# A change to a kernel

A Trainium2 kernel in Tile for eight cores. Each change is traced through the code before it is run; then its result is given, and at the end why.

## The inputs

From the reference program:

~~~python
D_MODEL = 1024
BATCH = 1
SEQ = 2048
DEPTH = 1
N_META = 16
BLOCK = 128
PAD = BLOCK - N_META
HEAD_DIM = 64
SB_HEADS = 8
SB_WIDTH = SB_HEADS * HEAD_DIM
SWA_Q_HEADS = 16
SWA_KV_HEADS = 2
SWA_GROUP = SWA_Q_HEADS // SWA_KV_HEADS
SWA_WIDTH = SWA_Q_HEADS * HEAD_DIM
SWA_KV_WIDTH = SWA_KV_HEADS * HEAD_DIM
WINDOW = 128
ROPE_THETA = 10000.0
RMS_EPS = 1e-6
SPLITS = (SB_WIDTH, SB_WIDTH, SB_WIDTH, SWA_WIDTH, SWA_KV_WIDTH, SWA_KV_WIDTH, SB_WIDTH, SWA_WIDTH, D_MODEL, D_MODEL)
IN_COLS = sum(SPLITS)
kernel_name = "hybrid_stickbreak_swa_sink_gated"
_drawn_inputs = setup_float32
def setup_float32(seed: int = 0) -> dict:
    key = jax.random.key(0)
    ks = jax.random.split(key, 10)
    f32 = jnp.float32
    x = jax.random.normal(ks[0], (BATCH, SEQ, D_MODEL), f32)
    meta_tokens = jax.random.normal(ks[1], (N_META, D_MODEL), f32)
    norm_gain = 1.0 + 0.02 * jax.random.normal(ks[2], (DEPTH, D_MODEL), f32)
    w_in = jax.random.normal(ks[3], (DEPTH, D_MODEL, IN_COLS), f32) * D_MODEL ** -0.5
    w_branch_sb = jax.random.normal(ks[4], (DEPTH, SB_WIDTH, D_MODEL), f32) * SB_WIDTH ** -0.5
    w_branch_swa = jax.random.normal(ks[5], (DEPTH, SWA_WIDTH, D_MODEL), f32) * SWA_WIDTH ** -0.5
    w_out = jax.random.normal(ks[6], (DEPTH, D_MODEL, D_MODEL), f32) * D_MODEL ** -0.5
    attn_sinks = jax.random.normal(ks[7], (DEPTH, SWA_Q_HEADS), f32)
    final_norm_gain = 1.0 + 0.02 * jax.random.normal(ks[8], (D_MODEL,), f32)
    return {"x": x, "meta_tokens": meta_tokens, "norm_gain": norm_gain, "w_in": w_in,
            "w_branch_sb": w_branch_sb, "w_branch_swa": w_branch_swa, "w_out": w_out,
            "attn_sinks": attn_sinks, "final_norm_gain": final_norm_gain}
def setup_float32(seed=0):
    import zlib
    import numpy as np
    out = dict(_drawn_inputs(seed))
    spreads = {}
    factors = {'meta_tokens': 4.942, 'norm_gain': 8.0, 'attn_sinks': 8.0, 'final_norm_gain': 3.0}
    for name, (base, spread) in spreads.items():
        noise = np.random.default_rng([zlib.crc32(name.encode()), seed]).standard_normal(out[name].shape)
        drawn = base * np.exp(spread * noise) if base else spread * noise
        out[name] = __import__('jax').numpy.asarray(drawn.astype(out[name].dtype))
    for name, factor in factors.items():
        out[name] = (out[name] * factor).astype(out[name].dtype)
    return out
def setup_inputs():
    return {k: jnp.asarray(v).astype(jnp.bfloat16) for k, v in setup_float32(0).items()}
~~~

## The kernel

This version passes the check below. Parts that the changes do not touch are left out, as marked.

~~~python
import numpy as np
import concourse.bass as bass
import concourse.tile as tile
from concourse import mybir
DT = mybir.dt
ALU = mybir.AluOpType
ACT = mybir.ActivationFunctionType
F32, BF16, F16 = DT.float32, DT.bfloat16, DT.float16
GROUPS = [list(range(8))]
NB = 16
T = 2176
PAD = 112
NEG = -1.0e30
O_SBQ, O_SBK, O_SBV, O_SWQ, O_SWK, O_SWV, O_SBZ, O_SWZ, O_GSB, O_GSW = (
    0, 512, 1024, 1536, 2560, 2688, 2816, 3328, 4352, 5376)
def input_shard_spec():
    return {"attn_sinks": (None, ("core_a", "core_b", "hbm"))}
def _tables():
    half = 32
    inv = 10000.0 ** (-np.arange(half, dtype=np.float64) / half)
    pos = np.arange(T, dtype=np.float64) - PAD
    ang = inv[:, None] * pos[None, :]
# ... lines 23 to 39 left out
_PRIO = dict(
# ... lines 41 to 116 left out
_PEN = 14
_ENG = dict(
# ... lines 119 to 154 left out
    at = {e: 0.0 for e in engines}
    at.update(X=0.0, ACT=1.1, DVE=1.6)
# ... lines 157 to 212 left out
def kernel(tc, ins, outs):
# ... lines 214 to 224 left out
    groups = [(14, 2), (12, 2), (10, 2), (8, 2), (6, 2), (4, 2), (2, 2), (0, 2)]
# ... lines 226 to 228 left out
    for q in qs:
        R = 128 // q
# ... lines 231 to 234 left out
    d_pack = nc.inline_tensor(np.concatenate(parts, 1), name="c_pack")
    pid = nc.sync.partition_id()
    from contextlib import ExitStack
    es = ExitStack()
    with es:
        cst = es.enter_context(tc.tile_pool(name="cst", bufs=1))
        big = es.enter_context(tc.tile_pool(name="big", bufs=1))
        wk = es.enter_context(tc.tile_pool(name="wk", bufs=2))
        sm = es.enter_context(tc.tile_pool(name="sm", bufs=4))
        psum = es.enter_context(tc.tile_pool(name="psum", bufs=1, space=bass.MemoryType.PSUM))
        bank_t = [psum.tile([128, 512], F32, name=f"bank{i}") for i in range(8)]
# ... lines 246 to 262 left out
        eg = es.enter_context(tc.tile_pool(name="eg", bufs=1))
        ecm = ExitStack()
        ea = ecm.enter_context(tc.tile_pool(name="ea", bufs=1))
        ew = ecm.enter_context(tc.tile_pool(name="ew", bufs=2))
        xrow = x[0].rearrange("(b r p) d -> p b r d", b=2, r=8)
        xs = [ea.tile([128, 1024], BF16, name=f"xs{i}") for i in range(3)]
        xnp = [ea.tile([128, 1024], F16, name=f"xn{i}") for i in range(3)]
        nc.sync.dma_start(out=xs[1][:, 0:512], in_=xrow[:, 0, bass.ds(pid, 1), 0:512])
        nc.sync.dma_start(out=xs[1][:, 512:1024], in_=xrow[:, 0, bass.ds(pid, 1), 512:1024])
        nc.sync.dma_start(out=xs[2][:], in_=xrow[:, 1, bass.ds(pid, 1), :])
        idp = cst.tile([128, 256], F16, name="idp")
        nc.gpsimd.dma_start(out=idp[:], in_=d_id[:, :])
        ident, perm = idp[:, 0:128], idp[:, 128:256]
        mhalf = cst.tile([128, 1], F32, name="mhalf")
        nc.gpsimd.memset(mhalf[:], -0.5)
        nc.vector.memset(xs[0][:], 0.0)
        gk = cst.tile([128, 8], BF16, name="gk")
        gkf = cst.tile([128, 8], F32, name="gkf")
# ... lines 281 to 283 left out
        wst = ea.tile([128, 8, 512], BF16, name="wst")
        wkst = ea.tile([128, 8, 256], BF16, name="wkst")
        csr = ea.tile([128, 3, 2, 128], F16, name="csr")
        xT = [ea.tile([128, 8, 128], F16, name=f"xT{i}") for i in range(3)]
        xg = [None, None]
        xg[0] = [eg.tile([128, 8, 512], F16, tag=f"eg{h}", name=f"xg0{h}") for h in range(2)]
        Wkv = ea.tile([128, 8, 256], F16, name="Wkv")
        KB = ea.tile([128, 2, 192], F16, name="KB")
        xg[1] = eg.tile([128, 8, 1024], F16, tag="eg2", name="xg1")
        W = ea.tile([128, 8, 512], F16, name="W")
        cs = ea.tile([128, 2, 2048], F16, name="cs")
        nc.sync.dma_start(out=gk[:], in_=ins["norm_gain"].rearrange("o (k p) -> p (o k)", p=128))
        nc.sync.dma_start(out=wst[:, :, 0:64], in_=wqkv[:, :, 0, bass.ds(pid * 64, 64)])
        nc.sync.dma_start(out=wst[:, :, 64:128], in_=wqkv[:, :, 1, bass.ds(pid * 64, 64)])
        nc.sync.dma_start(out=wst[:, :, 128:256], in_=wv[:, :, bass.ds(pid * 128 + O_SWQ, 128)])
        pack = cst.tile([128, int(offs[-1])], F32, name="pack")
        pk_ = [pack[:, int(offs[i]):int(offs[i + 1])] for i in range(len(parts))]
# ... lines 301 to 304 left out
        sink = cst.tile([128, 2], BF16, name="sink")
        nsink = cst.tile([128, 2], F32, name="nsink")
        smkb = [cst.tile([128, 2, 257], F32, name=f"smk{i}") for i in range(2)]
        gbq, fgq = {}, {}
        for q in qs:
            gbq[q] = cst.tile([128, 1024 // q], BF16, name=f"gbq{q}")
            fgq[q] = cst.tile([128, 1024 // q], BF16, name=f"fgq{q}")
        own = {}
        def after(dma, inst):
            tc.add_manual_dep(dma.ins, inst.ins.name, mybir.DependencyInfo(mybir.DependencyClass.Sync, mybir.DependencyReason.DATA), reason="load order")
        def nosync(inst, prev):
            tc.add_manual_dep(inst.ins, prev.ins.name, mybir.DependencyInfo(mybir.DependencyClass.NoSync, mybir.DependencyReason.DATA), reason="issue order")
            return inst
        sp_last = []
        def in_turn(d):
            nosync(d, sp_last[-1])
            sp_last.append(d)
        def later_loads(gate0):
            ds_ = [nc.sync.dma_start(out=wkst[:], in_=wv[:, :, O_SWK:O_SWK + 256]),
                   nc.sync.dma_start(out=csr[:, 1:3, :, :], in_=d_csr[128:, :, :].rearrange(
                       "(b r p) s c -> p b r (s c)", b=2, r=8)[:, :, bass.ds(pid, 1), :]),
                   nc.sync.dma_start(out=wst[:, :, 256:320], in_=wqkv[:, :, 2, bass.ds(pid * 64, 64)]),
                   nc.sync.dma_start(out=wst[:, :, 320:384], in_=wv[:, :, bass.ds(pid * 64 + O_SBZ, 64)]),
                   nc.sync.dma_start(out=wst[:, :, 384:512], in_=wv[:, :, bass.ds(pid * 128 + O_SWZ, 128)]),
                   nc.sync.dma_start(out=pack[:], in_=d_pack[:, :]),
                   nc.sync.dma_start(out=cs[:, :, 0:1024], in_=d_cst[:, :, 0:1024])]
            for d in ds_:
                after(d, gate0)
            return ds_[-2]
        XO = big.tile([128, 8, 256], BF16, name="XO")
        for lo, nb in groups:
            own[lo] = XO[:, lo // 2, :]
        def last_loads(gate1):
            for d in (nc.sync.dma_start(out=sink[:], in_=ins["attn_sinks"][0, :].partition_broadcast(128)),
                      nc.sync.dma_start(out=csr[:, 0, :, :], in_=d_csr[0:128, :, :])):
                after(d, gate1)
        def own_loads(gate2):
            ds_ = [nc.sync.dma_start(out=cs[:, :, 1024:2048], in_=d_cst[:, :, 1024:2048])]
            src = x[0].rearrange("(g r s) d -> r s g d", s=8, r=32)
            for jq in range(4):
                rs_, c_ = slice(jq * 32, jq * 32 + 32), slice(jq * 256, jq * 256 + 256)
                ds_.append(nc.sync.dma_start(out=XO[rs_, :, :], in_=src[:, bass.ds(pid, 1), :, c_].rearrange("r o g d -> r (o g) d")))
            for jq in range(4):
                rs_, c_ = slice(jq * 32, jq * 32 + 32), slice(jq * 256, jq * 256 + 256)
                ds_.append(nc.sync.dma_start(out=gbq[4][rs_, :], in_=ins["norm_gain"][0, c_].partition_broadcast(32)))
                ds_.append(nc.sync.dma_start(out=fgq[4][rs_, :], in_=ins["final_norm_gain"][c_].partition_broadcast(32)))
            for d in ds_:
                after(d, gate2)
            sp_last.append(ds_[-1])
        QT = big.tile([128, 2048], F16, name="QT")
        KT = big.tile([128, T], F16, name="KT")
        SQ = big.tile([128, 2, 2048], F16, name="SQ")
        V = big.tile([128, 17, 64], F16, name="V")
        SZ = big.tile([128, NB, 192], F16, name="SZ")
        OG = SZ[:].rearrange("p b c -> p (b c)").bitcast(BF16).rearrange("p (b c) -> p b c", b=NB)
        KVL = big.tile([128, 8, 2, 192], F16, name="KVL")
        KV0 = big.tile([128, 192], F16, name="KV0")
        HI, LO = 9 * 128, 8 * 128
        Ph = [big.tile([128, HI + 1], F32, name=f"Ph{i}") for i in range(2)]
        Pl = [big.tile([128, LO + 1], F32, name=f"Pl{i}") for i in range(2)]
        wh = [big.tile([128, HI], BF16, name=f"wh{i}") for i in range(2)]
        wl = [big.tile([128, LO], BF16, name=f"wl{i}") for i in range(2)]
        nc.vector.memset(KT[64:128, :], 0.0)
        nc.vector.memset(QT[64:128, :], 0.0)
        def rms_tail(ss_ap, n=1):
            ms = sm.tile([128, 4], F32, name="ms")
            nc.vector.tensor_scalar(ms[:, :n], ss_ap, 1.0 / 1024, 1e-6, ALU.mult, ALU.add)
            rs = sm.tile([128, 4], F32, name="rs")
            nc.gpsimd.tensor_tensor(rs[:, :n], ms[:, :n], mhalf[:].to_broadcast([128, n]), ALU.pow)
            return rs
        pst = {}
        def prep_a(i):
            xn = xnp[i]
            ss = sm.tile([128, 2], F32, name="hss", bufs=3)
            if i == 1:
                nc.scalar.activation(xn[:, 0:512], xs[i][:, 0:512], ACT.Square, accum_out=ss[:, 0:1])
                nc.vector.tensor_tensor_reduce(xn[:, 512:1024], xs[i][:, 512:1024], xs[i][:, 512:1024], 1.0, 1024e-6,
                                               ALU.mult, ALU.add, ss[:, 1:2])
            else:
                nc.scalar.activation(xn[:], xs[i][:], ACT.Square, accum_out=ss[:, 0:1])
            pst[i] = ss
        def prep_r(i):
            ss = pst[i]
            ms = sm.tile([128, 1], F32, name="hms", bufs=3)
            if i == 1:
                nc.vector.tensor_scalar(ms[:], ss[:, 0:1], ss[:, 1:2], 1.0 / 1024, ALU.add, ALU.mult)
            else:
                nc.vector.tensor_scalar(ms[:], ss[:, 0:1], 1.0 / 1024, 1e-6, ALU.mult, ALU.add)
            rs = pst[i] = sm.tile([128, 1], F32, name="hrs", bufs=3)
            nc.gpsimd.tensor_tensor(rs[:], ms[:], mhalf[:], ALU.pow)
        def prep_n(i, c0, c1, act=False):
            if act:
                nc.scalar.activation(xnp[i][:, c0:c1], xs[i][:, c0:c1], ACT.Copy, scale=pst[i][:, 0:1])
            else:
                nc.vector.tensor_scalar(xnp[i][:, c0:c1], xs[i][:, c0:c1], pst[i][:, 0:1], None, ALU.mult)
        def prep_c(i, k0=0, k1=8, act=False):
            pt = pbank([128, 8, 128], F16)
            for k in range(k0, k1):
                nc.tensor.transpose(pt[:, k, :], xnp[i][:, 128 * k:128 * (k + 1)], ident)
            if act:
                return nc.scalar.copy(xT[i][:, k0:k1, :], pt[:, k0:k1, :])
            return nc.vector.tensor_copy(xT[i][:, k0:k1, :], pt[:, k0:k1, :])
        def warm(n):
            wb = pbank([128, 256], F32)
            for _ in range(n):
                nc.tensor.matmul(wb, ident, idp[:], start=True, stop=True)
        hs = ExitStack()
        hc = hs.enter_context(tc.collective(replica_groups=GROUPS, shared_outs=[xg[0][0][:], xg[0][1][:], xg[1][:], KVL[:]], sems=4))
        def head_send(i, dst, src, pat):
            inc = hc.remote_dma_broadcast_einops(dst, src, remote_sem=hc.sems[i], **pat)
            hc.wait_inc(hc.sems[i], inc, acquire=[dst])
        def send_x0(h):
            head_send(h, xg[0][h][:], xT[1][:, 4 * h:4 * h + 4, :].rearrange("p k t -> p (k t)"), dict(repeat="R p c -> S p R c"))
        def send_x1():
            head_send(2, xg[1][:], xT[2][:].rearrange("p k t -> p (k t)"), dict(repeat="R p c -> S p R c"))
        def xgk(g, k):
            t, k = (xg[0][k // 4], k % 4) if g == 0 else (xg[1], k)
            return t[:, :, 128 * k:128 * k + 128]
        def fold(eng, dst, src, lo, hi):
            for k in range(8):
                if eng is nc.scalar:
                    eng.activation(dst[:, k, lo:hi], src[:, k, lo:hi], ACT.Copy, scale=gkf[:, k:k + 1])
                else:
                    eng.tensor_scalar(dst[:, k, lo:hi], src[:, k, lo:hi], gkf[:, k:k + 1], None, ALU.mult)
        KVS = ea.tile([128, 8, 2, 192], F16, tag="wkst", name="KVS")
        kst = {}
        def kv_a(i):
# ... lines 432 to 434 left out
            raw = ew.tile([128, 256], F16, name="rawk")
            nc.scalar.copy(raw[:], pk[:, :256])
            t1 = ew.tile([128, 128], F16, name="t1k")
            t2 = ew.tile([128, 128], F16, name="t2k")
# ... lines 439 to 442 left out
            kr = ew.tile([128, 2, 2, 64], F16, name="kr")
# ... lines 444 to 461 left out
        def kv(kb):
            if kb == 0:
                return KV0
            return KVL[:, (kb - 1) % 8, (kb - 1) // 8, :]
        tst = {}
        def t_mm(g, c, w0):
            pa = pbank([128, 512], F32)
            for k in range(8):
                nc.tensor.matmul(pa[:], W[:, k, w0:w0 + 128], xgk(g, k)[:, 4 * c:4 * c + 4, :],
                                 start=k == 0, stop=k == 7)
            return pa
        hp = {}
        def t_part(c, w0, h):
            if h == 0:
                hp[c, w0] = pbank([128, 512], F32)
            for k in range(4 * h, 4 * h + 4):
                nc.tensor.matmul(hp[c, w0], W[:, k, w0:w0 + 128], xgk(0, k)[:, 4 * c:4 * c + 4, :],
                                 start=k == 0, stop=k == 7)
        def proj_qk(g, c):
            c0 = 1024 * g + 512 * c
            pa = hp[c, 0]
            nc.scalar.copy(QT[0:64, c0:c0 + 512], pa[0:64, :])
            nc.vector.tensor_copy(KT[0:64, 128 + c0:640 + c0], pa[64:128, :])
        def proj_sq(g, c):
            pb = hp[c, 128]
            raw = ew.tile([128, 512], F16, name="raw")
            nc.scalar.copy(raw[:], pb[:])
            tst[g, c] = raw
        def proj_rope(g, c):
            c0 = 1024 * g + 512 * c
            sl = slice(c0, c0 + 512)
            raw = tst[g, c]
            pr = pbank([128, 512], F32)
            nc.tensor.matmul(pr[:], perm, raw[:], start=True, stop=True)
            t1 = ew.tile([128, 512], F16, name="t1")
            nc.vector.tensor_tensor(t1[:], raw[:], cs[:, 0, sl], ALU.mult)
            t2 = ew.tile([128, 512], F16, name="t2")
            nc.vector.tensor_tensor(t2[:], pr[:], cs[:, 1, sl], ALU.mult)
            nc.vector.tensor_tensor(SQ[0:64, 0, sl], t1[0:64, :], t2[0:64, :], ALU.add)
            nc.vector.tensor_tensor(SQ[64:128, 1, sl], t1[64:128, :], t2[64:128, :], ALU.add)
        def proj_r(g, r):
            b = 8 * g + r
            pa = pbank([128, 2, 256], F32)
            for i in range(2):
                for k in range(8):
                    nc.tensor.matmul(pa[:, i, :], xgk(g, k)[:, r + i, :], W[:, k, 256:512],
                                     start=k == 0, stop=k == 7)
            sg = ew.tile([128, 2, 192], F32, name="sg")
            nc.scalar.activation(sg[:], pa[:, :, 64:256], ACT.Tanh, scale=0.5)
            nc.vector.tensor_copy(V[:, b + 1:b + 3, :], pa[:, :, 0:64])
            nc.vector.scalar_tensor_tensor(SZ[:, b:b + 2, :], sg[:], 1.0, pa[:, :, 64:256], ALU.add, ALU.mult)
        def proj_meta():
            pa = pbank([128, 512], F32)
            for k in range(8):
                nc.tensor.matmul(pa[:, :128], W[:, k, 0:128], xT[0][:, k, :], start=k == 0, stop=k == 7)
            for k in range(8):
                nc.tensor.matmul(pa[:, 128:192], xT[0][:, k, :], W[:, k, 256:320], start=k == 0, stop=k == 7)
            nc.vector.tensor_copy(KT[0:64, 0:128], pa[64:128, :128])
            nc.vector.tensor_copy(V[:, 0, :], pa[:, 128:192])
        ng = len(groups)
        dims = {lo: (8 // nb, 128 * nb, 16 * nb) for lo, nb in groups}
        def half(t, k, lo):
            q, N, RW = dims[lo]
            n = N // 128
            return t[:, k % n, (k // n) * RW:(k // n) * RW + RW]
        sst = {}
        def sw_scores(b):
# ... lines 529 to 540 left out
        def sw_max(bs):
            nmx = sm.tile([128, 2, 2], F32, name="nmx", bufs=16)
            for i, b in enumerate(bs):
                smk = smkb[slot_of["smk", b]]
                mask = msw if b else msw0
                for h in range(2):
                    nc.vector.tensor_tensor_reduce(smk[:, h, 0:256], sst[b]["sc"][:, 256 * h:256 * h + 256], mask, -0.125,
                                                   nsink[:, h:h + 1], ALU.add, ALU.min, nmx[:, i, h:h + 1])
                sst[b]["smk"] = smk
            sst[bs] = nmx
        def sw_exp(bs):
            nmx = sst[bs]
            den = sm.tile([128, 2, 2], F32, name="den", bufs=16)
            for i, b in enumerate(bs):
                pe = wk.tile([128, 2, 258], BF16, name="pe", bufs=3)
                for h in range(2):
                    nc.scalar.activation(pe[:, h, 0:257], sst[b]["smk"][:, h, :], ACT.Exp, bias=nmx[:, i, h:h + 1],
                                         scale=-1.0, accum_out=den[:, i, h:h + 1])
                sst[b]["pe"] = pe
            sst[bs] = (den,)
        def sw_trans(b):
            st = sst[b]
            pt = pbank([128, 8, 128], BF16)
            for q in range(4):
                nc.tensor.transpose(pt[:, q, :], st["pe"][:, q // 2, 128 * (q % 2):128 * (q % 2) + 128], identb)
            pT = wk.tile([128, 4, 128], BF16, name="pT", bufs=3)
            nc.vector.tensor_copy(pT[:], pt[:, 0:4, :])
            st["pT"] = pT
        def sw_pv(bs):
            po = pbank([128, 4, 128], F32)
            for i, b in enumerate(bs):
                for h in range(2):
                    for s in range(2):
                        nc.tensor.matmul(po[:, i, 64 * h:64 * h + 64], sst[b]["pT"][:, 2 * h + s, :], kv(b + s)[:, 128:192],
                                         start=s == 0, stop=s == 1)
            sst[bs] = sst[bs] + (po,)
        def sw_inv(bs):
            (den,) = sst[bs]
            rd = sm.tile([128, 2, 2], F32, name="rd", bufs=16)
            nc.vector.reciprocal(rd[:, :len(bs)], den[:, :len(bs)])
            sst[bs] = (rd,)
        def sw_out(bs):
            rd, po = sst[bs]
            for i, b in enumerate(bs):
                for h in range(2):
                    c = slice(64 + 64 * h, 128 + 64 * h)
                    nc.vector.scalar_tensor_tensor(OG[:, b, c], po[:, i, 64 * h:64 * h + 64], rd[:, i, h:h + 1], SZ[:, b, c],
                                                   ALU.mult, ALU.mult)
        bst = {}
        def segs(b):
            nk = b + 2
            n_hi = (nk + 1) // 2
            i_ = bst[b]["i"]
            return ((nk - n_hi, nk, Ph[i_], wh[i_], HI), (0, nk - n_hi, Pl[i_], wl[i_], LO))
        def sb_z(b, i_):
            bst[b] = {"i": i_}
            nk = b + 2
            for k0, k1, P, w, ext in segs(b):
                off = ext - 128 * (k1 - k0)
                f0 = PAD if k0 == 0 else 0
                for c in range(k0, k1, 4):
                    lo = max(PAD, 128 * c)
                    hi = min(128 * (c + 4), 128 * k1)
                    z = pbank([128, 512], F32)
                    last = hi == 128 * nk
                    nc.tensor.matmul(z[:, :hi - lo], QT[:, 128 * b:128 * b + 128], KT[:, lo:hi], start=True, stop=not last)
                    if last:
                        nc.tensor.matmul(z[:, hi - lo - 128:hi - lo], identb, msb, start=False, stop=True)
                    p0 = off + lo - 128 * k0
                    nc.scalar.activation(P[:, p0:p0 + hi - lo], z[:, :hi - lo], ACT.Sigmoid, scale=-0.125)
        def sb_scan(b):
            prev = None
            for k0, k1, P, w, ext in segs(b):
                off = ext - 128 * (k1 - k0)
                f0 = PAD if k0 == 0 else 0
                if prev is not None:
                    nc.vector.tensor_copy(P[:, ext:ext + 1], prev)
                rev = P[:, off + f0:ext][:, ::-1]
                nc.vector.tensor_tensor_scan(rev, rev, rev, 1.0 if prev is None else prev, ALU.mult, ALU.bypass)
                prev = P[:, off:off + 1]
        def sb_sub(b):
            for k0, k1, P, w, ext in segs(b):
                off = ext - 128 * (k1 - k0)
                f0 = PAD if k0 == 0 else 0
                nc.gpsimd.tensor_tensor(w[:, f0:128 * (k1 - k0)], P[:, off + f0 + 1:ext + 1], P[:, off + f0:ext], ALU.subtract)
        def sb_trans(b):
            wT = wk.tile([128, 17, 128], BF16, name="wT")
            bst[b]["wT"] = wT
            for k0, k1, P, w, ext in segs(b):
                for c in range(k0, k1, 5):
                    n = min(5, k1 - c)
                    pt = pbank([128, 8, 128], BF16)
                    for q in range(n):
                        nc.tensor.transpose(pt[:, q, :], w[:, 128 * (c - k0 + q):128 * (c - k0 + q + 1)], identb)
                    nc.scalar.copy(wT[:, c:c + n, :], pt[:, :n, :])
        def sb_out(b):
            nk = b + 2
            wT = bst[b]["wT"]
            po = pbank([128, 4, 128], F32)
            for q in reversed(range(nk)):
                nc.tensor.matmul(po[:, 0, 0:64], wT[:, q, :], V[:, q, :], start=q == nk - 1, stop=q == 0)
            nc.vector.scalar_tensor_tensor(OG[:, b, 0:64], po[:, 0, 0:64], 0.5, SZ[:, b, 0:64], ALU.mult, ALU.mult)
        def bcast(dst, src, stream, **kw):
            with tc.collective(replica_groups=GROUPS, shared_outs=[dst], sems=1, stream=stream) as cc:
                (recv,) = cc.sems
                inc = cc.remote_dma_broadcast_einops(dst, src, remote_sem=recv, **kw)
                cc.wait_inc(recv, inc, acquire=[dst])
        nc.gpsimd.memset(SQ[64:128, 0, :], 0.0)
        prep_a(1)
# ... lines 650 to 692 left out
        def op(name, alt, fn, deps=(), acq=(), rel=(), table=None, prio=0.0):
            if isinstance(alt[0], str):
                alt = [alt]
            kind = {"pp": "zp", "z": "zp"}
            acq = [a for k in acq for a in ([(kind.get(k[0], k[0]), k[1]), ("ps", k[1])] if k[0] in ("pp", "pt", "z", "po") else [k])]
            rel = [a for k in rel for a in ([(kind.get(k[0], k[0]), k[1]), ("ps", k[1])] if k[0] in ("pp", "pt", "z", "po") else [k])]
            ops[name] = dict(alt=alt, fn=fn, deps=list(deps), acq=acq, rel=rel, table=table, prio=prio, eng=None)
        def evac(n):
            return [("ACT", 0.833e-3 * n + 0.06), ("DVE", 0.52e-3 * n + 0.08)]
        def evac32(n):
            return [("ACT", 0.833e-3 * n + 0.06), ("DVE", 1.05e-3 * n + 0.07)]
        T_ = {}
        C = 0.53e-3
        def copy(e, dst, src):
            if e == "ACT":
                nc.scalar.copy(dst, src)
            else:
                nc.vector.tensor_copy(dst, src)
        op("kvl", ("X", 5.0), None)
        op("xg1", ("X", 2.3), None)
# ... lines 713 to 716 left out
        def meta1(e):
            pa = T_["meta"] = pbank([128, 512], F32)
            for k in range(8):
                nc.tensor.matmul(pa[:, :128], W[:, k, 0:128], xT[0][:, k, :], start=k == 0, stop=k == 7)
            for k in range(8):
                nc.tensor.matmul(pa[:, 128:192], xT[0][:, k, :], W[:, k, 256:320], start=k == 0, stop=k == 7)
        op("meta", ("PE", 0.85), meta1, acq=[("pp", "meta")])
        def meta2(e):
            nc.vector.tensor_copy(KT[0:64, 0:128], T_["meta"][64:128, :128])
            nc.vector.tensor_copy(V[:, 0, :], T_["meta"][:, 128:192])
        op("meta_e", ("DVE", 0.35), meta2, ["meta"], rel=[("pp", "meta")])
        def m0(e):
            pk = T_["k0"] = pbank([128, 512], F32)
            for k in range(8):
                nc.tensor.matmul(pk[:, :256], xT[0][:, k, :], Wkv[:, k, :], start=k == 0, stop=k == 7)
        op("k0", ("PE", 1.1), m0, acq=[("pp", "k0")])
        def m1(e):
            raw = T_["k0r"] = ew.tile([128, 256], F16, name="rawk")
            nc.scalar.copy(raw[:], T_["k0"][:, :256])
        op("k0r", ("ACT", 0.27), m1, ["k0"], rel=[("pp", "k0")])
        def m2(e):
            raw = T_["k0r"]
            t1 = ew.tile([128, 128], F16, name="t1k")
            t2 = ew.tile([128, 128], F16, name="t2k")
# ... lines 741 to 744 left out
            kr = T_["k0k"] = ew.tile([128, 2, 2, 64], F16, name="kr")
# ... lines 746 to 750 left out
        def m3(e):
            pt = T_["k0t"] = pbank([128, 8, 128], F16)
            for g in range(2):
                nc.tensor.transpose(pt[:, g, :], T_["k0k"][:, g, :, :].rearrange("p d c -> p (d c)"), ident)
        op("k0t", ("PE", 0.14), m3, ["k0x"], acq=[("pt", "k0t")])
        def m4(e):
            copy(e, KB[:, :, 0:128], T_["k0t"][:, 0:2, :])
            in_turn(nc.sync.dma_start(out=KV0[:], in_=KB[:, bass.ds(pid // 4, 1), :]))
        op("k0e", evac(256), m4, ["k0t"], rel=[("pt", "k0t")])
        op("kv0", ("X", 3.0), None, ["k0e"])
        def proj_ops(g, c, done_q, done_s):
            i = (g, c)
            def qk(e):
                T_["qk", i] = t_mm(g, c, 0)
            c0 = 1024 * g + 512 * c
            if not done_q:
                op(f"qk{g}{c}", ("PE", 4096 * C), qk, ["xg1"] if g else [], acq=[("pp", f"qk{g}{c}")])
                op(f"Q{g}{c}", evac32(512), lambda e: copy(e, QT[0:64, c0:c0 + 512], T_["qk", i][0:64, :]),
                   [f"qk{g}{c}"], rel=[("pp", f"qk{g}{c}")])
                op(f"K{g}{c}", evac32(512), lambda e: copy(e, KT[0:64, 128 + c0:640 + c0], T_["qk", i][64:128, :]),
                   [f"qk{g}{c}"], rel=[("pp", f"qk{g}{c}")])
            else:
                op(f"Q{g}{c}", ("X", 0.0), None)
                op(f"K{g}{c}", ("X", 0.0), None)
            if not done_s:
                def sq(e):
                    T_["sq", i] = t_mm(g, c, 128)
                op(f"sq{g}{c}", ("PE", 4096 * C), sq, ["xg1"] if g else [], acq=[("pp", f"sq{g}{c}")])
                def rw(e):
                    raw = tst[g, c] = ew.tile([128, 512], F16, name="raw")
                    copy(e, raw[:], T_["sq", i][:])
# ... lines 782 to 784 left out
            def rp(e):
                T_["rp", i] = pbank([128, 512], F32)
                nc.tensor.matmul(T_["rp", i][:], perm, tst[g, c][:], start=True, stop=True)
            op(f"rp{g}{c}", ("PE", 0.28), rp, [f"rw{g}{c}"], acq=[("pp", f"rp{g}{c}")])
            sl = slice(c0, c0 + 512)
            def rx(e):
                t2 = T_["t2", i] = ew.tile([128, 512], F16, name="t2")
                nc.vector.tensor_tensor(t2[:], T_["rp", i][:], cs[:, 1, sl], ALU.mult)
            def rt(e):
                t1 = T_["t1", i] = ew.tile([128, 512], F16, name="t1")
                (nc.vector if e == "DVE" else nc.gpsimd).tensor_tensor(t1[:], tst[g, c][:], cs[:, 0, sl], ALU.mult)
            def ra(e):
                t1, t2 = T_["t1", i], T_["t2", i]
                en = nc.vector if e == "DVE" else nc.gpsimd
                en.tensor_tensor(SQ[0:64, 0, sl], t1[0:64, :], t2[0:64, :], ALU.add)
                en.tensor_tensor(SQ[64:128, 1, sl], t1[64:128, :], t2[64:128, :], ALU.add)
# ... lines 801 to 803 left out
        def projr_ops(g, r):
            b = 8 * g + r
            def mm(e):
                pa = T_["R", b] = pbank([128, 2, 256], F32)
                for i in range(2):
                    for k in range(8):
                        nc.tensor.matmul(pa[:, i, :], xgk(g, k)[:, r + i, :], W[:, k, 256:512],
                                         start=k == 0, stop=k == 7)
            op(f"R{b}", ("PE", 4096 * C), mm, ["xg1"] if g else [], acq=[("pp", f"R{b}")])
            def th(e):
                sg = T_["sg", b] = ew.tile([128, 2, 192], F32, name="sg")
                nc.scalar.activation(sg[:], T_["R", b][:, :, 64:256], ACT.Tanh, scale=0.5)
# ... lines 816 to 834 left out
        def sb_ops(b, sl_):
# ... lines 836 to 838 left out
            for s, k0, k1, ext in (("h", nk - n_hi, nk, HI), ("l", 0, nk - n_hi, LO)):
# ... lines 840 to 842 left out
                for ci, c in enumerate(range(k0, k1, 4)):
                    lo = max(PAD, 128 * c)
                    hi = min(128 * (c + 4), 128 * k1)
                    last = hi == 128 * nk
                    nm = f"z{b}{s}{ci}"
                    def mm(e, lo=lo, hi=hi, last=last, nm=nm):
                        z = T_[nm] = pbank([128, 512], F32)
                        nc.tensor.matmul(z[:, :hi - lo], QT[:, 128 * b:128 * b + 128], KT[:, lo:hi], start=True, stop=not last)
                        if last:
                            nc.tensor.matmul(z[:, hi - lo - 128:hi - lo], identb, msb, start=False, stop=True)
                    deps = {f"Q{b // 8}{b // 4 % 2}"}
# ... lines 854 to 858 left out
                    elif s == "l":
                        deps.add(f"z{b}h0")
                    op(nm, ("PE", (hi - lo + (128 if last else 0)) * C), mm, sorted(deps), acq)
                    p0 = off + lo - 128 * k0
                    def sg(e, lo=lo, hi=hi, nm=nm, p0=p0, s=s):
                        P = (Ph if s == "h" else Pl)[sl_["P" + s, b]]
                        nc.scalar.activation(P[:, p0:p0 + hi - lo], T_[nm][:, :hi - lo], ACT.Sigmoid, scale=-0.125)
                    op("g" + nm, ("ACT", 0.833e-3 * (hi - lo) + 0.06), sg, [nm], rel=[("z", nm)], table="sig")
                    sigs.append("g" + nm)
                def sc(e, s=s, ext=ext, off=off, f0=f0):
                    P = (Ph if s == "h" else Pl)[sl_["P" + s, b]]
                    prev = None
                    if s == "l":
                        prev = Ph[sl_["Ph", b]][:, HI - 128 * n_hi:HI - 128 * n_hi + 1]
                        nc.vector.tensor_copy(P[:, ext:ext + 1], prev)
                    rev = P[:, off + f0:ext][:, ::-1]
                    nc.vector.tensor_tensor_scan(rev, rev, rev, 1.0 if prev is None else prev, ALU.mult, ALU.bypass)
# ... lines 876 to 878 left out
                def su(e, s=s, ext=ext, off=off, f0=f0, n=128 * (k1 - k0)):
                    P = (Ph if s == "h" else Pl)[sl_["P" + s, b]]
                    w = (wh if s == "h" else wl)[sl_["w" + s, b]]
                    (nc.vector if e == "DVE" else nc.gpsimd).tensor_tensor(w[:, f0:n], P[:, off + f0 + 1:ext + 1], P[:, off + f0:ext], ALU.subtract)
                op(f"u{b}{s}", [("POOL", 2.17e-3 * n_ + 0.1), ("DVE", 1.05e-3 * n_ + 0.08)], su, [f"s{b}{s}"], acq=[("w" + s, b)], rel=[("P" + s, b)])
                for c in range(k0, k1, 5):
                    n = min(5, k1 - c)
                    nm = f"t{b}{s}{c}"
                    def tr(e, s=s, c=c, n=n, k0=k0, nm=nm):
                        if ("wT", b) not in T_:
                            T_["wT", b] = wk.tile([128, 17, 128], BF16, name="wT")
                        pt = T_[nm] = pbank([128, 8, 128], BF16)
                        w = (wh if s == "h" else wl)[sl_["w" + s, b]]
                        for q in range(n):
                            nc.tensor.transpose(pt[:, q, :], w[:, 128 * (c - k0 + q):128 * (c - k0 + q + 1)], identb)
                    first = s == "h" and c == k0
                    op(nm, ("PE", 0.077 * n), tr, [f"u{b}{s}"] + ([] if first else [f"t{b}h{nk - n_hi}"]),
                       [("pt", nm)] + ([("wT", b)] if first else []), [("w" + s, b)])
# ... lines 897 to 899 left out
            def pv(e):
                po = T_["po", b] = pbank([128, 4, 128], F32)
                for q in reversed(range(nk)):
                    nc.tensor.matmul(po[:, 0, 0:64], T_["wT", b][:, q, :], V[:, q, :], start=q == nk - 1, stop=q == 0)
# ... lines 904 to 907 left out
        def sw_ops(b):
            def sc(e):
                sst[b] = {}
                sw_scores(b)
# ... lines 912 to 914 left out
            def tr(e):
                pt = T_["pt", b] = pbank([128, 8, 128], BF16)
                for q in range(4):
                    nc.tensor.transpose(pt[:, q, :], sst[b]["pe"][:, q // 2, 128 * (q % 2):128 * (q % 2) + 128], identb)
            op(f"r{b}", ("PE", 0.27), tr, [f"p{b}"], [("pt", f"r{b}")], [("pe", b)])
            def cp(e):
                sst[b]["pT"] = wk.tile([128, 4, 128], BF16, name="pT", bufs=3)
                copy(e, sst[b]["pT"][:], T_["pt", b][:, 0:4, :])
# ... lines 923 to 930 left out
        def oa(e):
            ss = T_["oss"] = sm.tile([128, 8], F32, name="ss4")
            for i in range(8):
                xn = ew.tile([128, 512], F16, tag=f"xno{i % 2}", name="xno")
                nc.scalar.activation(xn[:, 0:256], XO[:, i, :], ACT.Square, accum_out=ss[:, i:i + 1])
        op("xo", ("X", 9.0), None)
        op("oa", ("ACT", 3.2), oa, ["xo"], [("xno", "oa0"), ("xno", "oa1")], [("xno", "oa0"), ("xno", "oa1")])
        def ob(e):
            pq = T_["opq"] = pbank([128, 4, 128], F32)
            nc.tensor.matmul(pq[:, 0, 0:8], eq[4], T_["oss"][:], start=True, stop=True)
        op("ob", ("PE", 0.25), ob, ["oa"], [("po", "own")])
        def oc(e):
            ms = T_["oms"] = sm.tile([128, 8], F32, name="oms")
            nc.vector.tensor_scalar(ms[:, :ng], T_["opq"][:, 0, 0:ng], 1.0 / 1024, 1e-6, ALU.mult, ALU.add)
        op("oc", ("DVE", 0.07), oc, ["ob"], rel=[("po", "own")])
        def od(e):
            rs = own["rs"] = sm.tile([128, 8], F32, name="ors")
            nc.gpsimd.tensor_tensor(rs[:, :ng], T_["oms"][:, :ng], mhalf[:].to_broadcast([128, ng]), ALU.pow)
        op("od", ("POOL", 1.65), od, ["oc"])
        for i in range(4):
            def oe(e, i=i):
                xn = T_["oxn", i] = ew.tile([128, 512], F16, tag=f"xno{i % 2}", name="xno")
                for u in range(2):
                    g_ = 2 * i + u
                    if e == "ACT":
                        nc.scalar.activation(xn[:, 256 * u:256 * u + 256], XO[:, g_, :], ACT.Copy, scale=own["rs"][:, g_:g_ + 1])
                    else:
                        nc.vector.tensor_scalar(xn[:, 256 * u:256 * u + 256], XO[:, g_, :], own["rs"][:, g_:g_ + 1], None, ALU.mult)
            op(f"oe{i}", [("ACT", 0.8), ("DVE", 0.4)], oe, ["od"], [("xno", f"oe{i}")])
            def oh(e, i=i):
                v = T_["oxn", i][:].rearrange("p (u n) -> p u n", u=2)
                (nc.vector if e == "DVE" else nc.gpsimd).tensor_tensor(v, v, gbq[4][:].unsqueeze(1).to_broadcast([128, 2, 256]), ALU.mult)
            op(f"oh{i}", [("DVE", 0.35), ("POOL", 1.12)], oh, [f"oe{i}", "gq"])
            def of(e, i=i):
                pt = T_["opt", i] = pbank([128, 8, 128], F16)
                for c in range(4):
                    nc.tensor.transpose(pt[:, c, :], T_["oxn", i][:, 128 * c:128 * c + 128], ident)
            op(f"of{i}", ("PE", 0.27), of, [f"oh{i}"], [("pt", f"of{i}")], [("xno", f"oe{i}")])
            def og(e, i=i):
                xnT = T_["xnT", i] = big.tile([128, 4, 128], F16, name=f"xnT{i}")
                copy(e, xnT[:], T_["opt", i][:, 0:4, :])
# ... lines 972 to 974 left out
        def open_late(e):
            ecm.close()
            late = es.enter_context(tc.tile_pool(name="late", bufs=1, reuse_waits="tile"))
            lt2 = es.enter_context(tc.tile_pool(name="lt2", bufs=3, reuse_waits="tile"))
            late_open.extend([late, lt2])
            wt["Ws"] = late.tile([128, 8, 1024], BF16, name="Ws")
            wt["Wo"] = late.tile([128, 8, 1024], BF16, name="Wo")
            wt["Wb"] = late.tile([128, 4, 1024], BF16, name="Wb")
            in_turn(nc.sync.dma_start(out=wt["Ws"][:], in_=ins["w_branch_swa"][0].rearrange("(k p) c -> p k c", p=128)))
            in_turn(nc.sync.dma_start(out=wt["Wb"][:], in_=ins["w_branch_sb"][0].rearrange("(k p) c -> p k c", p=128)))
            in_turn(nc.sync.dma_start(out=wt["Wo"][:], in_=ins["w_out"][0].rearrange("(k p) c -> p k c", p=128)))
        last_early = ["k0e", "S00", "S01", "S10", "S11"] + [f"SZ{b}" for b in range(0, 16, 2)] + [f"V{b}" for b in range(0, 16, 2)] + [f"og{i}" for i in range(4)]
        op("late", ("X", 0.0), open_late, last_early)
# ... lines 988 to 992 left out
        def load_g0(e):
            wt["Wg0"] = [eg.tile([128, 8, 512], BF16, tag=f"eg{h}", name=f"Wg0{h}") for h in range(2)]
            for h in range(2):
                in_turn(nc.sync.dma_start(out=wt["Wg0"][h][:], in_=wv[:, :, O_GSB + 512 * h:O_GSB + 512 * h + 512]))
            for i in range(4):
                G = big.tile([128, 2, 2, 256], BF16, name=f"G{i}")
                T_["Gp", i] = G
                for u in range(2):
                    T_["Gt", 4 * i + 2 * u] = G[:, :, u, :]
        def load_g1(e):
            w1 = eg.tile([128, 8, 1024], BF16, tag="eg2", name="Wg1")
            wt["Wg1"] = [w1[:, :, 512 * h:512 * h + 512] for h in range(2)]
            in_turn(nc.sync.dma_start(out=w1[:], in_=wv[:, :, O_GSW:O_GSW + 1024]))
        op("lg0", ("X", 0.0), load_g0, ["R0", "R2", "R4", "R6"])
        op("Wg0d", ("DMA", 6.0), None, ["lg0"])
# ... lines 1008 to 1011 left out
        for w_ in range(2):
            for i in range(4):
                def gm(e, w_=w_, i=i):
                    pg = T_["G", w_, i] = pbank([128, 2, 256], F32)
                    for u in range(2):
                        for k in range(8):
                            for jq in range(4):
                                nc.tensor.matmul(pg[jq * 32:jq * 32 + 32, u, :], T_["xnT", i][:, 2 * u + k % 2, (k // 2) * 32:(k // 2) * 32 + 32],
                                                 wt[f"Wg{w_}"][jq // 2][:, k, 256 * (jq % 2):256 * (jq % 2) + 256],
                                                 start=k == 0, stop=k == 7)
                op(f"g{w_}{4 * i}", ("PE", 2.15), gm, [f"Wg{w_}", f"og{i}"], [("pp", f"g{w_}{i}")])
# ... lines 1023 to 1026 left out
        def fin_ops(i, lo, nb):
            q, NQ, RW = dims[lo]
            sc_ = NQ / 512
            nt = NQ // 128
            def ex(e):
                ROs[lo] = RO = late_open[1].tile([RW, 8, 192], BF16, name="RO")[:]
                bcast(RO, OG[:, lo:lo + nb, :], "x", rearrange="R (a S) b c -> S (b a) R c")
# ... lines 1034 to 1036 left out
            def f0b(e):
                pt = T_["f0", lo] = pbank([128, 12, RW], BF16)
                for c in range(8):
                    nc.tensor.transpose(pt[:, 4 + c, :], ROs[lo][:, c, 64:192], identb[0:RW, 0:RW])
                for c in range(8):
                    nc.tensor.transpose(pt[c % 2 * 64:c % 2 * 64 + 64, c // 2, :], ROs[lo][:, c, 0:64], identb[0:RW, 0:RW])
            op(f"f0b{lo}", ("PE", 0.5), f0b, [f"A{lo}"], [("pt", f"f0{lo}")], [("RO", lo)])
            def f0c(e):
                T_["ROT", lo] = late_open[1].tile([128, 12, RW], BF16, name="ROT")[:]
                copy(e, T_["ROT", lo], T_["f0", lo])
            op(f"f0c{lo}", evac(12 * RW), f0c, [f"f0b{lo}"], [("ROT", lo)], rel=[("pt", f"f0{lo}")])
            for nm, Wn, k0, nk, gi in (("M2", "Ws", 4, 8, 1), ("M", "Wb", 0, 4, 0)):
                def ym(e, nm=nm, Wn=Wn, k0=k0, nk=nk):
                    py = T_["y", nm, lo] = pbank([128, NQ], F32)
                    for k in range(nk):
                        for jq in range(q):
                            nc.tensor.matmul(py[jq * RW:jq * RW + RW, :], T_["ROT", lo][:, k0 + k, :], wt[Wn][:, k, jq * NQ:jq * NQ + NQ],
                                             start=k == 0, stop=k == nk - 1)
                op(f"y{nm}{lo}", ("PE", 0.31 * nk * sc_), ym, [f"f0c{lo}", Wn], [("pp", f"y{nm}{lo}")], [("ROT", lo)])
                def ys(e, nm=nm, gi=gi):
                    dst = T_[nm, lo] = late_open[0].tile([128, NQ], BF16, name=nm, bufs=3)[:]
                    nc.vector.scalar_tensor_tensor(dst, T_["Gt", lo][:, gi, :], 1.0, T_["y", nm, lo][:], ALU.add, ALU.mult)
                op(f"v{nm}{lo}", ("DVE", 0.08 + 0.54 * sc_), ys, [f"y{nm}{lo}", f"G{gi}{lo // 4 * 4}"], [(nm, lo)], [("pp", f"y{nm}{lo}")])
            def va(e):
                (nc.vector if e == "DVE" else nc.gpsimd).tensor_tensor(T_["M", lo], T_["M", lo], T_["M2", lo], ALU.add)
            op(f"va{lo}", [("DVE", 0.21), ("POOL", 0.6)], va, [f"vM{lo}", f"vM2{lo}"])
            def f2a(e):
                pt = T_["f2", lo] = pbank([128, 4, 128], BF16)
                for c in range(nt):
                    nc.tensor.transpose(pt[:, c, :], T_["M", lo][:, 128 * c:128 * c + 128], identb)
            op(f"f2a{lo}", ("PE", 0.08 * nt), f2a, [f"va{lo}"], [("pt", f"f2{lo}")], [("M", lo)])
            def f2b(e):
                T_["MT", lo] = late_open[1].tile([128, nt, 128], BF16, name="MT")
                copy(e, T_["MT", lo][:, :nt, :], T_["f2", lo][:, :nt, :])
            op(f"f2b{lo}", evac(128 * nt), f2b, [f"f2a{lo}"], [("MT", lo)], [("pt", f"f2{lo}")])
            def f2c(e):
                py = T_["h", lo] = pbank([128, NQ], F32)
                for k in range(8):
                    for jq in range(q):
                        nc.tensor.matmul(py[jq * RW:jq * RW + RW, :], half(T_["MT", lo], k, lo), wt["Wo"][:, k, jq * NQ:jq * NQ + NQ],
                                         start=k == 0, stop=k == 7)
            op(f"f2c{lo}", ("PE", 2.15 * sc_), f2c, [f"f2b{lo}", "Wo"], [("pp", f"h{lo}")], [("MT", lo)])
            def f2d(e):
                H = T_["H", lo] = late_open[1].tile([128, NQ], F32, name="H")[:]
                nc.vector.scalar_tensor_tensor(H, T_["h", lo][:], 0.5, own[lo], ALU.mult, ALU.add)
            op(f"f2d{lo}", ("DVE", 0.08 + 0.54 * sc_), f2d, [f"f2c{lo}"], [("H", lo)], [("pp", f"h{lo}")])
            def f2e(e):
                ss = T_["ss", lo] = sm.tile([128, 1], F32, name="ss")
                if e == "ACT":
                    nc.scalar.activation(T_["M2", lo], T_["H", lo], ACT.Square, accum_out=ss[:])
                else:
                    nc.vector.tensor_tensor_reduce(T_["M2", lo], T_["H", lo], T_["H", lo], 1.0, 0.0, ALU.mult, ALU.add, ss[:])
            op(f"f2e{lo}", [("ACT", 0.19 + 0.43 * sc_), ("DVE", 0.4)], f2e, [f"f2d{lo}"], rel=[("M2", lo)])
            def f3a(e):
                pq = T_["pq", lo] = pbank([128, 4, 128], F32)
                nc.tensor.matmul(pq[:, 0, 0:1], eq[q], T_["ss", lo][:], start=True, stop=True)
            op(f"f3a{lo}", ("PE", 0.2), f3a, [f"f2e{lo}"], [("po", f"f{lo}")])
            def f3b(e):
                ms = T_["ms", lo] = sm.tile([128, 4], F32, name="ms")
                nc.vector.tensor_scalar(ms[:, :1], T_["pq", lo][:, 0, 0:1], 1.0 / 1024, 1e-6, ALU.mult, ALU.add)
            op(f"f3b{lo}", ("DVE", 0.07), f3b, [f"f3a{lo}"], rel=[("po", f"f{lo}")])
            def f3c(e):
                rs = T_["rs", lo] = sm.tile([128, 4], F32, name="rs")
                nc.gpsimd.tensor_tensor(rs[:, :1], T_["ms", lo][:, :1], mhalf[:], ALU.pow)
            op(f"f3c{lo}", ("POOL", 0.55), f3c, [f"f3b{lo}"])
            def f3d(e):
                FO = T_["FO", lo] = late_open[1].tile([128, NQ], BF16, name="FO")
                nc.vector.scalar_tensor_tensor(FO[:, :NQ], T_["H", lo], T_["rs", lo][:, 0:1], fgq[q][:], ALU.mult, ALU.mult)
            op(f"f3d{lo}", ("DVE", 0.1 + 0.6 * sc_), f3d, [f"f3c{lo}"], [("FO", lo)], [("H", lo)])
            nu = NQ // 256
            for h in range(nu):
                def ag(e, h=h):
                    ALL = late_open[1].tile([128, 8, 256], BF16, name="ALL")
                    bcast(ALL[:], T_["FO", lo][:, 256 * h:256 * h + 256], next(turn), repeat="R p c -> S p R c")
                    dst = out[0, 128 * lo:128 * (lo + nb), :].rearrange("(r s) d -> r s d", s=8)
                    for jq in range(q):
                        c0 = jq * NQ + 256 * h
                        queue = nc.scalar if lo == T_["last"] and jq % 2 else nc.sync
                        queue.dma_start(out=dst[:, :, c0:c0 + 256], in_=ALL[jq * RW:jq * RW + RW, :, :])
                op(f"ag{h}_{lo}", ("POOL", 0.8), ag, [f"f3d{lo}"], [("ALL", (lo, h))])
                op(f"agd{h}_{lo}", ("DMA", 1.5), None, [f"ag{h}_{lo}"])
                op(f"agx{h}_{lo}", ("X", 1.8), None, [f"agd{h}_{lo}"], rel=[("FO", lo)])
                op(f"outd{h}_{lo}", ("DMA", 1.65), None, [f"agx{h}_{lo}"])
                op(f"out{h}_{lo}", ("X", 2.0), None, [f"outd{h}_{lo}"], rel=[("ALL", (lo, h))])
        for i, (lo, nb) in enumerate(groups):
            fin_ops(i, lo, nb)
        pools = dict(ps=8, zp=5, pt=2, po=2, Ph=2, Pl=2, wh=2, wl=2, wT=2, smk=2, pe=3, pT=3, raw=2, t1=2, t2=2, sg=2, xno=2,
                     M=3, M2=3, ROT=3, MT=3, H=3, FO=3, ALL=3, RO=3)
        ops["R0"]["alt"] = [("X", 0.0)]
        r0_bank = banks["next"] = 4
        ops["R0"]["fn"]("PE")
        ops["R0"]["fn"] = None
        kv_b(1)
        kv_b(2)
        proj_rope(0, 0)
        head_send(3, KVL[:].rearrange("p r b c -> p r (b c)"), KVS[:].rearrange("p r b c -> p r (b c)"),
                  dict(rearrange="R p S c -> S p R c"))
        own_loads(nc.gpsimd.memset(Ph[1][:, HI:HI + 1], 1.0))
        hs.close()
        nc.gpsimd.tensor_scalar(nsink[:], sink[:], -1.0, None, ALU.mult)
        for i in range(2):
            nc.gpsimd.tensor_copy(smkb[i][:, :, 256], nsink[:])
        prep_c(0, 0, 8)
        for n, o in ops.items():
            o["prio"] += _PRIO.get(n, 0.0)
            o["eng"] = _ENG.get(n)
        order_, held, _ = _plan(ops, pools, 0.2, _PEN)
        slot_of.update(held)
        T_["last"] = [lo for _, n, _, _ in order_ for lo, _ in groups if n == f"f3d{lo}"][-1]
        bank_of = {held["ps", "R0"]: r0_bank}
        for _, n, _, _ in order_:
            for k in ops[n]["acq"]:
                if k[0] == "ps" and held[k] not in bank_of:
                    while banks["next"] in bank_of.values():
                        banks["next"] = (banks["next"] + 1) % 8
                    bank_of[held[k]] = banks["next"]
        for _, n, e, _ in order_:
            if ops[n]["fn"]:
                banks["cur"] = next((bank_of[held[k]] for k in ops[n]["acq"] if k[0] == "ps"), None)
                ops[n]["fn"](e)
~~~

## The check

Each version is built for the chip and then run in the instruction-level simulator with its race detector on. The run must end, and the outputs must be finite and agree with the reference within bounds. A version can fail by a data race, a semaphore race, a deadlock, NaN or inf, wrong values, a read of memory that it has not written, or a refusal by the build. The simulator fills memory that was never written with NaN and refuses most reads of bytes that still belong to an earlier tile. Tile gives a tile its slot at its first write; tiles of one tag take their slots in the order in which the code first writes them, while other ready work may be reordered; a deadlock over slots is found when the kernel is built.

## Change 1, to the kernel above

~~~diff
--- before.py
+++ after.py
@@ -1109,10 +1109,7 @@
                     ALL = late_open[1].tile([128, 8, 256], BF16, name="ALL")
                     bcast(ALL[:], T_["FO", lo][:, 256 * h:256 * h + 256], next(turn), repeat="R p c -> S p R c")
                     dst = out[0, 128 * lo:128 * (lo + nb), :].rearrange("(r s) d -> r s d", s=8)
-                    for jq in range(q):
-                        c0 = jq * NQ + 256 * h
-                        queue = nc.scalar if lo == T_["last"] and jq % 2 else nc.sync
-                        queue.dma_start(out=dst[:, :, c0:c0 + 256], in_=ALL[jq * RW:jq * RW + RW, :, :])
+                    nc.sync.dma_start(out=dst.rearrange("r s (j c) -> j r s c", j=q), in_=ALL[:].rearrange("(j r) s c -> j r s c", j=q))
                 op(f"ag{h}_{lo}", ("POOL", 0.8), ag, [f"f3d{lo}"], [("ALL", (lo, h))])
                 op(f"agd{h}_{lo}", ("DMA", 1.5), None, [f"ag{h}_{lo}"])
                 op(f"agx{h}_{lo}", ("X", 1.8), None, [f"agd{h}_{lo}"], rel=[("FO", lo)])
@@ -1142,7 +1139,6 @@
             o["eng"] = _ENG.get(n)
         order_, held, _ = _plan(ops, pools, 0.2, _PEN)
         slot_of.update(held)
-        T_["last"] = [lo for _, n, _, _ in order_ for lo, _ in groups if n == f"f3d{lo}"][-1]
         bank_of = {held["ps", "R0"]: r0_bank}
         for _, n, _, _ in order_:
             for k in ops[n]["acq"]:
~~~

### Trace

1. Hunk by hunk.
 - Hunk 1, in `ag`: the loop of `q` output DMAs, with `queue` either `nc.scalar` or `nc.sync`, becomes a single `nc.sync.dma_start`. It touches tile `ALL` (tag ALL, pool lt2, bufs=3) and DRAM `out`. Both operands are now four-dimensional rearrangements.
 - Hunk 2: the assignment `T_["last"]` is removed. It touches no memory.

2. Hunk 2. Does anything still read `T_["last"]`? The one printed reader was `lo == T_["last"]` in the removed loop. Parts of `fin_ops` are left out, but no printed line reads it now. `order_` is still used below. The removal closes.

3. Hunk 1, shapes. `groups` holds eight pairs, all with nb = 2, so `dims[lo]` = (8 // 2, 128·2, 16·2) = (4, 256, 32). `nu = NQ // 256` = 1, so h is only 0. `dst` covers 256 rows, viewed as r = 32, s = 8, d = 1024. Splitting `(j c)` with j=4 gives [4, 32, 8, 256]. `ALL` is [128, 8, 256], and `(j r)` with j=4 also gives [4, 32, 8, 256]. The shapes agree.

4. Do the logical elements agree? Old trip jq = 0 moved partitions 0..31 to columns 0..255, jq = 2 moved 64..95 to 512..767, and jq = 3 moved 96..127 to 768..1023. New index (j, r, s, c) names partition 32j + r and column 256j + c. For lo = 14 (first), lo = 8 and lo = 0 (last in the list) only the row base 128·lo changes. Coverage is 4·32·8·256 = 262144 elements, equal to 256·1024, each named once. The mapping is right as arithmetic, and `h` missing from the expression costs nothing because h = 0.

5. Ordering. `bcast` writes `ALL[:]` and ends in `cc.wait_inc(recv, inc, acquire=[dst])`. The new DMA reads the same tile after it, a traced read-after-write. Reuse of an ALL slot on the fourth group must wait for one reader instead of four, and that reader covers the entire tile. Output rows are disjoint between groups. Removing the scalar-queue DMAs removes no wait on which another printed line relies, since each waited for its own tile. No race or semaphore question remains here.

6. Operand form on the SBUF side. A row of `ALL` is 8·256 = 2048 elements. The pattern is j: step 32 rows, count 4; r: step 1 row, count 32; s: step 256, count 8; c: step 1, count 256. Dimension 1 steps whole partitions. The Trainium skill's DMA page says that an SBUF-side pattern whose non-leading dimension steps partitions takes the partition from dimension 0 only and addresses wrong bytes. Taken as written, j would select partitions 0, 32, 64, 96, while r = 1 would start 4096 bytes further along the same partition, outside the tile's row.

7. Can the pattern be folded to avoid that? On SBUF, the flat steps of j and r would fold, since j's 32 rows are r's 1 row·32: 128 partitions by 2048 contiguous elements, two dimensions.
 On DRAM the steps are j 256, r 8192, s 1024, c 1. There r and s fold (8·1024 = 8192), giving j(4), rs(256), c(256). The folds differ: j and r cannot fold in DRAM because 32·8192 is not 256; r and s cannot fold on SBUF because r is a partition step; s and c cannot fold in DRAM because 256 is not 1024.
 A common nest for both sides therefore needs all four dimensions j, r, s, c.

8. Was this need present before? The old pair was `dst[:, :, c0:c0 + 256]` with [32, 8, 256] and `ALL[jq * RW:jq * RW + RW, :, :]`, three dimensions with the partition leading. The load of `XO` is likewise split over jq with `r (o g) d`, three dimensions, and the weight loads are p, k, c. No printed plain DMA needs a common four-dimensional nest with partitions split over two dimensions. Whether the builder accepts a pair that needs four dimensions is not stated by the Trainium skill.

9. Descriptor count, queried because four DMAs become one. Runs of 256 elements number 128·8 = 1024, at most 256 per engine if only four engines serve. That is far below 65,535, so no hang follows. Dtype is BF16 on `ALL`; `out` is written by the same queue type as before, with no new cast.

10. Weighing. Values, ordering, slots and the removed name all hold. The single serious fault is the operand form of the merged DMA: either the two sides cannot be brought to one legal nest at build time, or the unfolded SBUF pattern reads outside its rows. The build meets it first and on every schedule. A pass remains possible if each side is folded independently, with SBUF becoming plain [128, 2048]. The forecast is a refusal at the build over the four-dimensional pair.

Verdict before the run: the build refuses it (chance of passing: 34 in 100).

### Result

The version read memory that it had not written, or went out of bounds.

~~~text
concourse.bass_interp.WorkerFailure: Worker process crashed during simulation: 1 (exit code 1), 2 (exit code 1), 3 (exit code 1), 4 (exit code 1), 6 (exit code 1), 8 (exit code 1)
Worker 1 raised ValueError: ALL_2384: access pattern [[65536, 4], [256, 256], [1, 256]] at element offset 0, with 2-byte elements, spans bytes [0, 131072) of each partition, counted from the tensor's first byte there, but the tensor's bytes there are [0, 4096). On trn2 a run past the end does not wrap into the next partition: it lands on whatever is allocated after the tensor in the same one. Keep the access inside the tensor, or allocate one tensor that covers the whole range
(The other workers' errors are in this exception's `raised`, and on stderr.)
~~~

## Why change 1 failed

Another version passed the same check. Against the failing version:

~~~diff
--- before.py
+++ after.py
@@ -1109,7 +1109,9 @@
                     ALL = late_open[1].tile([128, 8, 256], BF16, name="ALL")
                     bcast(ALL[:], T_["FO", lo][:, 256 * h:256 * h + 256], next(turn), repeat="R p c -> S p R c")
                     dst = out[0, 128 * lo:128 * (lo + nb), :].rearrange("(r s) d -> r s d", s=8)
-                    nc.sync.dma_start(out=dst.rearrange("r s (j c) -> j r s c", j=q), in_=ALL[:].rearrange("(j r) s c -> j r s c", j=q))
+                    for jq in range(q):
+                        c0 = jq * NQ + 256 * h
+                        nc.sync.dma_start(out=dst[:, :, c0:c0 + 256], in_=ALL[jq * RW:jq * RW + RW, :, :])
                 op(f"ag{h}_{lo}", ("POOL", 0.8), ag, [f"f3d{lo}"], [("ALL", (lo, h))])
                 op(f"agd{h}_{lo}", ("DMA", 1.5), None, [f"ag{h}_{lo}"])
                 op(f"agx{h}_{lo}", ("X", 1.8), None, [f"agd{h}_{lo}"], rel=[("FO", lo)])
~~~

`in_=ALL[:].rearrange("(j r) s c -> j r s c", j=q)` splits the partition axis in two. `ALL` is [128, 8, 256], so a row is 2048 elements, or 4096 bytes. With q = 4, j steps 32 rows (65536 elements), r steps one row (2048), s steps 256 and c steps 1. Since 2048 = 8·256, r and s merge into [256, 256], which gives the printed pattern [[65536, 4], [256, 256], [1, 256]].

The deciding rule is in the message and on the Trainium skill's SBUF and DMA pages: only dim 0 chooses partitions, and later steps stay in that partition. So j picks partitions 0, 32, 64 and 96. The other two dims then cover 256·256 elements, [0, 131072) bytes, where only [0, 4096) belong to the tile. Only r = 0 lies inside; r = 1 already starts at byte 4096.

The repair's `for jq in range(q)` with `in_=ALL[jq * RW:jq * RW + RW, :, :]` makes dim 0 step one row over 32 partitions, with 8·256 elements in each. That cures the fault rather than silencing the check. A chip would be harmed: the skill reports such DMAs building and running on trn2 but reading whatever lies after the tensor, so 31 of every 32 rows sent to `out` would be unrelated bytes. This kernel on a chip is not run.

The trace in hindsight. Step 6 found the cause and its arithmetic: "r = 1 would start 4096 bytes further along the same partition". Step 7 then turned away from it.

It claimed that "r and s cannot fold on SBUF because r is a partition step", assuming the pattern keeps partitions apart from elements. The flat steps, 2048 for r and 256 for s with count 8, fold exactly, as the message shows. Step 7 itself noted that r and s fold in DRAM (8·1024 = 8192). Both sides therefore share the nest j, (r s), c, and "needs all four dimensions" is false.

Step 10 rested the forecast on that count and ranked a build refusal first. The DMA page cited in step 6 describes this form as one that "Builds and runs but mis-addresses", which pointed to an access out of bounds. No refusal was reported, and the passing version's output DMA splits no partition axis.

The escape in step 10, folding SBUF to plain [128, 2048], is not what was emitted. Steps 2 to 4 hold as arithmetic over flat indices, and so does the ordering in step 5: the passing version also lacks the `T_["last"]` assignment and sends every piece on `nc.sync`. Step 5's "that reader covers the entire tile" is false for the emitted pattern, which reaches the tile's bytes on partitions 0, 32, 64 and 96 only. For the same reason step 10's "Values" do not hold, as step 6 had already implied.

To carry over. When several DMAs over partition slices of an SBUF tile are merged through a rearrange that splits the partition axis, write out the step and count of each dim: if a later dim that steps whole rows folds with the dims inside it, and both sides share the folded nest, compare the folded span with the tile's bytes per partition, and expect an out-of-range access rather than a refusal over the number of dims.
